# A change to a kernel

A Trainium2 kernel in Tile for eight cores. Each change is traced through the code before it is run; then its result is given, and at the end why.

## The inputs

From the reference program:

~~~python
D_MODEL = 1024
BATCH = 1
SEQ = 256
DEPTH = 2
HEAD_DIM = 64
N_ATTN_HEADS = D_MODEL // HEAD_DIM
N_DIFF_HEADS = N_ATTN_HEADS // 4
DIL_GROUPS = ((128, 1), (512, 4), (2048, 16))
HEADS_PER_DIL = (N_ATTN_HEADS - N_DIFF_HEADS) // len(DIL_GROUPS)
N_DIL_HEADS = HEADS_PER_DIL * len(DIL_GROUPS)
DIL_WIDTH = N_DIL_HEADS * HEAD_DIM
DIFF_QK_DIM = HEAD_DIM // 2
DIFF_QK_WIDTH = N_DIFF_HEADS * 2 * DIFF_QK_DIM
DIFF_V_WIDTH = N_DIFF_HEADS * HEAD_DIM
ATTN_IN_WIDTH = 3 * DIL_WIDTH + 2 * DIFF_QK_WIDTH + DIFF_V_WIDTH
ATTN_SPLITS = [DIL_WIDTH, 2 * DIL_WIDTH, 3 * DIL_WIDTH,
               3 * DIL_WIDTH + DIFF_QK_WIDTH, 3 * DIL_WIDTH + 2 * DIFF_QK_WIDTH]
BLOCK = 128
HGRN_HEADS = 8
HGRN_EXPAND = 128
HGRN_FORGET_DIM = HGRN_HEADS * HGRN_EXPAND
HGRN_VDIM = D_MODEL // HGRN_HEADS
HGRN_CHUNK = 64
HGRN_IN_WIDTH = 2 * HGRN_FORGET_DIM + 2 * D_MODEL
D_FF = 2816
N_EXPERTS = 8
TOP_K = 2
D_FF_EXPERT = 3584
N_EVEN = (DEPTH + 1) // 2
N_ODD = DEPTH // 2
def setup_float32(seed: int = 0) -> dict:
    key = jax.random.key(0)
    ks = iter(jax.random.split(key, 40))
    nrm = lambda shape, scale: jax.random.normal(next(ks), shape, F32) * scale
    gain = lambda shape: 1.0 + nrm(shape, 0.02)
    D, E, O = D_MODEL, N_EVEN, N_ODD
    return {
        "x": nrm((BATCH, SEQ, D), 1.0),
        "attn_norm": gain((E, D)),
        "attn_w_in": nrm((E, D, ATTN_IN_WIDTH), D ** -0.5),
        "dil_q_gain": gain((E, HEAD_DIM)),
        "dil_k_gain": gain((E, HEAD_DIM)),
        "diff_q_gain": gain((E, DIFF_QK_DIM)),
        "diff_k_gain": gain((E, DIFF_QK_DIM)),
        "diff_lambda_q1": nrm((E, DIFF_QK_DIM), 0.1),
        "diff_lambda_k1": nrm((E, DIFF_QK_DIM), 0.1),
        "diff_lambda_q2": nrm((E, DIFF_QK_DIM), 0.1),
        "diff_lambda_k2": nrm((E, DIFF_QK_DIM), 0.1),
        "diff_out_gain": gain((E, HEAD_DIM)),
        "attn_w_out": nrm((E, D, D), D ** -0.5),
        "ffn_norm": gain((E, D)),
        "ffn_w_gate": nrm((E, D, D_FF), D ** -0.5),
        "ffn_w_up": nrm((E, D, D_FF), D ** -0.5),
        "ffn_w_down": nrm((E, D_FF, D), D_FF ** -0.5),
        "hgrn_norm": gain((O, D)),
        "hgrn_w_in": nrm((O, D, HGRN_IN_WIDTH), D ** -0.5),
        "hgrn_lb_logits": nrm((DEPTH, HGRN_FORGET_DIM), 0.5),
        "hgrn_out_gain": gain((O, HGRN_VDIM)),
        "hgrn_w_out": nrm((O, D, D), D ** -0.5),
        "moe_norm": gain((O, D)),
        "moe_w_router": nrm((O, D, N_EXPERTS), D ** -0.5),
        "moe_w_gate": nrm((O, N_EXPERTS, D, D_FF_EXPERT), D ** -0.5),
        "moe_w_up": nrm((O, N_EXPERTS, D, D_FF_EXPERT), D ** -0.5),
        "moe_w_down": nrm((O, N_EXPERTS, D_FF_EXPERT, D), D_FF_EXPERT ** -0.5),
    }
def setup_float32(seed=0):
    import zlib
    import numpy as np
    out = dict(_drawn_inputs(seed))
    spreads = {}
    factors = {'dil_q_gain': 3.86,
     'dil_k_gain': 2.762,
     'diff_q_gain': 3.966,
     'diff_k_gain': 3.127,
     'diff_lambda_q1': 2.787,
     'diff_lambda_k1': 8.0,
     'diff_out_gain': 2.781,
     'hgrn_out_gain': 2.766,
     'ffn_norm': 3.067,
     'moe_norm': 3.418}
    for name, (base, spread) in spreads.items():
        noise = np.random.default_rng([zlib.crc32(name.encode()), seed]).standard_normal(out[name].shape)
        drawn = base * np.exp(spread * noise) if base else spread * noise
        out[name] = __import__('jax').numpy.asarray(drawn.astype(out[name].dtype))
    for name, factor in factors.items():
        out[name] = (out[name] * factor).astype(out[name].dtype)
    return out
def setup_inputs():
    return {k: jnp.asarray(v).astype(jnp.bfloat16) for k, v in setup_float32(0).items()}
~~~

## The kernel

This version passes the check below. Parts that the changes do not touch are left out, as marked.

~~~python
import contextlib
import math
import numpy as np
import ml_dtypes
import concourse.bass as bass
from concourse import mybir
from concourse.kernels.custom_comms.mesh import tile_mesh_allgather_device, tile_mesh_alltoall_device
F32 = mybir.dt.float32
F16 = mybir.dt.float16
BF = mybir.dt.bfloat16
I32 = mybir.dt.int32
U16 = mybir.dt.uint16
AF = mybir.ActivationFunctionType
ALU = mybir.AluOpType
AX = mybir.AxisListType
ALL = ("core_a", "core_b", "hbm")
RG = [list(range(8))]
EPS = 1e-6
LAM_INIT = 0.8 - 0.6 * math.exp(-0.3 * 0)
def input_shard_spec():
    return {
        "attn_w_out": (None, None, ALL),
# ... lines 23 to 34 left out
    }
def const_tables():
    c = np.zeros((128, 640), np.float32)
    p = np.arange(128)
# ... lines 39 to 69 left out
class Bump:
    def __init__(self, base, size):
        self.o, self.end = base, base + size
    def __call__(self, nbytes):
        o = self.o
        self.o += (nbytes + 31) // 32 * 32
        assert self.o <= self.end, (self.o, self.end)
        return o
SZ = {F32: 4, F16: 2, BF: 2, I32: 4}
def kernel(tc, ins, outs):
# ... lines 80 to 87 left out
    TOTAL = P_SZ + X_SZ + E1_SZ + E2_SZ + GU_SZ
# ... lines 89 to 93 left out
    with tc.sbuf_pool(name="sb", bufs=1) as pool, nc.allow_low_precision("fp16 activations"), nc.allow_non_contiguous_dma("weights"), contextlib.ExitStack() as es, tc.manual_schedule(engines={mybir.EngineType.PE, mybir.EngineType.Activation, mybir.EngineType.DVE, mybir.EngineType.SP}):
        def T(b, name, shape, dt):
            n = SZ[dt]
            for s in shape[1:]:
                n *= s
            return pool.tile(shape, dt, name=name, offset=b(n))
        idt = T(bP, "idt", [128, 128], BF)
        ctab = T(bP, "ctab", [128, 512], BF)
        id16 = T(bP, "id16", [128, 128], F16)
# ... lines 103 to 109 left out
        col = T(bP, "col", [128, 6], F32)
# ... lines 111 to 113 left out
        onesb = T(bP, "onesb", [128, 128], BF)
        ones32 = T(bP, "ones32", [128, 128], F32)
        hallA_off = bP.o
        hallA = T(bP, "hallA", [128, 8, 256], F16)
        hallB_off = bP.o
        hallB = T(bP, "hallB", [128, 8, 256], F16)
# ... lines 120 to 137 left out
        whi = T(bX, "whi", [128, 8, 4, 128], BF)
# ... lines 139 to 160 left out
        g.dma_start(out=blk[:], in_=blk_d[:, :])
        def colload(t, c, ap, p0, n):
            g.dma_start(out=t[p0:p0 + n, c:c + 1], in_=ap.rearrange("o d -> d o"))
        for t, nd, nf in ((gqb, "dil_q_gain", "diff_q_gain"), (gkb, "dil_k_gain", "diff_k_gain")):
# ... lines 165 to 180 left out
        probes = []
        def wload(out_, in_, probe, units=2):
            nc.sync.dma_start(out=out_, in_=in_)
            probes.append((probe, units))
            while sum(u for _, u in probes) >= 8:
                nc.sync.value_load(probes.pop(0)[0])
        wout = ins["attn_w_out"][0]
        for f in range(2):
            for g2 in range(2):
                b = f * 2 + g2
                q0 = g2 * 64
                wload(wo[q0:q0 + 64, :, f, :], wout[b * 256:(b + 1) * 256, :].rearrange("(h j) d -> j h d", h=4), wo[q0:q0 + 1, 3, f, 126:128].bitcast(I32))
        def kload(t, src, n):
            for h in range(4):
                wload(t[:, 2 * h:2 * h + 2, :], src.rearrange("(k p) f -> p k f", p=128)[:, 2 * h:2 * h + 2, :], t[0:1, 2 * h + 1, n - 2:n].bitcast(I32))
# ... lines 196 to 206 left out
        def load_gu(b):
            pair = []
            for j, src in enumerate((mg, mu)):
                t = pool.tile([128, 8, 512], BF, name=f"wgu{b}_{j}", offset=GU0 + (2 * b + j) * 8192)
                kload(t, src[:, b * 512:(b + 1) * 512], 512)
                pair.append(t)
            wgu.append(pair)
        wdn = [None] * 7
        def load_dn(b):
            off = E10 + b * 8192 if b < 6 else GU0
            t = pool.tile([128, 4, 1024], BF, name=f"wdn{b}", offset=off)
            for h in range(4):
                wload(t[:, h, :], md[b * 512 + h * 128:b * 512 + h * 128 + 128, :], t[0:1, h, 1022:1024].bitcast(I32))
            wdn[b] = t
# ... lines 221 to 232 left out
        wps = psW.tile([128, 256], F32, name="wps")
        def warm(n):
            for _ in range(n):
                nc.tensor.matmul(wps[:], lhsT=wz[:, 0:128], rhs=wz[:], start=True, stop=True)
        def table(func):
            s.activation(tdum[0:1, 1:2], tdum[0:1, 0:1], func)
        vhalf = v.partition_id() % 2
        table(AF.Sqrt)
        warm(11)
        with tc.psum_pool(name="psA", bufs=1, reuse_waits="tile") as ps:
# ... lines 243 to 258 left out
            for i in range(2):
                pt = ps.tile([128, 8, 128], BF, name=f"ptx{i}", tag=f"b{i}")
# ... lines 261 to 278 left out
            pq = [ps.tile([128, 128], F32, name=f"pq{f}", tag=("b2", "b6")[f]) for f in range(2)]
            pk = [ps.tile([128, 256], F32, name=f"pk{f}", tag=("b3", "b0")[f]) for f in range(2)]
            pv = ps.tile([128, 2, 256], F32, name="pv", tag="b4")
# ... lines 282 to 303 left out
            psn = ps.tile([128, 3, 8], F32, name="psn", tag="b5")
# ... lines 305 to 312 left out
            vlist = [(t, z, k) for t in range(2) for z in range(2) for k in range(8)]
            def vproj(n):
                for t, z, k in vlist[:n]:
                    nc.tensor.matmul(pv[:, t, :], lhsT=(hi, lo)[z][:, k, t * 128:(t + 1) * 128], rhs=wqkv[:, k, 8:12, :], start=k + z == 0, stop=k + z == 8)
                del vlist[:n]
# ... lines 318 to 341 left out
            pE = [ps.tile([128, 3, 128], F32, name=f"pE{f}", tag=("b1", "b5")[f]) for f in range(2)]
# ... lines 343 to 350 left out
            sA = ps.tile([128, 512], F32, name="sA", tag="b0")
            sB = ps.tile([128, 256], F32, name="sB", tag="b6")
            sD = [ps.tile([128, 256], F32, name=f"sD{i}", tag=f"b{2 + i}") for i in range(2)]
# ... lines 354 to 366 left out
            Z = T(bA, "Z", [128, 3], F32)
# ... lines 368 to 387 left out
            pp4 = [ps.tile([128, 2, 128], F32, name=f"ppt{b}", tag=("b5", "b1", "b6", "b2")[b]) for b in range(4)]
            PT = T(Bump(hi_off, 4096), "PT", [128, 8, 128], F32)
            pm = [ps.tile([128, 128], F32, name=f"pm{f}", tag=("b3", "b4")[f]) for f in range(2)]
            pm2 = [None]
            pd = ps.tile([128, 128], F32, name="pd", tag="b0")
# ... lines 393 to 395 left out
            def pvm(b):
                f, g2 = b // 2, b % 2
                if b == 2:
                    pm2[0] = ps.tile([128, 128], F32, name="pm2", tag="b2")
                for t in range(2):
                    nc.tensor.matmul((pm2[0] if b == 2 else pm[f])[g2 * 64:(g2 + 1) * 64, :], lhsT=vs[:, t, b * 64:(b + 1) * 64], rhs=PT[:, 2 * b + t, :], start=t == 0, stop=t == 1)
            def ptm(b):
                for t in range(2):
                    o = (0, 512, 256)[b] + t * 128
                    nc.tensor.matmul(pp4[b][:, t, :], lhsT=Pm[:, o:o + 128], rhs=dg[:], start=True, stop=True)
# ... lines 406 to 429 left out
        def send_h(ph_, gc, h, hall, ss_in):
# ... lines 431 to 433 left out
            pr = psS.tile([128, 2], F32, name="pssr", tag="prs")
# ... lines 435 to 437 left out
            with tc.collective(replica_groups=RG, shared_outs=[hall[:], ss_in[:]], sems=2, stream="b") as cc:
# ... lines 439 to 441 left out
                cc.wait_inc(cc.sems[1], i1, acquire=[hall[:]])
        def rstd_token(ss_in):
            v.tensor_reduce(rtok[:], ss_in[:].rearrange("p r t -> p t r"), AX.X, ALU.add)
            s.activation(rtok[:], rtok[:], AF.Sqrt, bias=epsc[:], scale=1.0 / 1024)
            v.reciprocal(rtok[:], rtok[:])
        def bcast_mm(ps_tile, col_, scr):
            v.tensor_copy(scr[:], col_[:].unsqueeze(2).to_broadcast([128, 2, 128]))
            for t in range(2):
                nc.tensor.matmul(ps_tile[:, t * 128:(t + 1) * 128], lhsT=scr[:, t, :], rhs=id32, start=True, stop=True)
# ... lines 451 to 456 left out
        rstd = T(bP, "rstd", [128, 256], F32)
        rtok = T(bP, "rtok", [128, 2], F32)
        rex = T(bP, "rex", [128, 2, 128], F32)
# ... lines 460 to 463 left out
        if True:
            with tc.psum_pool(name="psO", bufs=1, reuse_waits="tile") as ps:
                po = ps.tile([128, 256], F32, name="po")
# ... lines 467 to 476 left out
            with tc.psum_pool(name="psF", bufs=1, reuse_waits="tile") as ps:
                FT = [(0, 128), (128, 128), (256, 96)]
# ... lines 479 to 485 left out
                prs = psS.tile([128, 256], F32, name="prs", tag="prs")
                pgt = []
                for i, (f0, fn) in enumerate(FT):
                    pg = [ps.tile([128, 256], F32, name=f"pg{i}{j}", tag=f"g{2 * (i % 2) + j}") for j in range(2)]
# ... lines 490 to 502 left out
                pd2 = [ps.tile([128, 2, 256], F32, name=f"pd2{i}", tag=f"g{i}") for i in (2, 3, 0, 1)]
# ... lines 504 to 515 left out
                pr2 = ps.tile([128, 256], F32, name="pr2", tag="g0")
# ... lines 517 to 521 left out
            with tc.psum_pool(name="psH", bufs=1, reuse_waits="tile") as ps:
                bH = Bump(E10, E1_SZ)
                lbv = T(bP, "lbv", [128, 4], F32)
                lb, olb, nolb = lbv[:, 1:2], lbv[:, 2:3], lbv[:, 3:4]
                d0 = T(bH, "d0", [128, 8, 32], F32)
                d1 = T(bH, "d1", [128, 8, 32], F32)
                PTm = T(bH, "PTm", [128, 2, 64], F16)
                g.memset(d1[:], 0.0)
                g.memset(PTm[:], 0.0)
                v.tensor_tensor(lbv[:, 0:1], col[:, 5:6], col[:, 4:5], ALU.subtract)
                v.tensor_scalar(rex[:, 0, :], id32, col[:, 2:3], None, ALU.mult)
                pg2 = ps.tile([128, 128], F32, name="pg2", tag="t3")
                nc.tensor.matmul(pg2[:], lhsT=ones32[:], rhs=rex[:, 0, :], start=True, stop=True)
                v.tensor_copy(g2row[:], pg2[:])
                warm(6)
                rstd_token(ssA[1])
                table(AF.Sigmoid)
                prs = psS.tile([128, 256], F32, name="prs2", tag="prs")
                pp = {}
                for a in (1, 0, 2, 3):
                    if a == 2:
                        pvh = ps.tile([128, 2, 128], F32, name="pvh", tag="t1")
                        for t in range(2):
                            for k in range(8):
                                nc.tensor.matmul(pvh[:, t, :], lhsT=hallB[:, k, t * 128:(t + 1) * 128], rhs=whi[:, k, 2, :], start=k == 0, stop=k == 7)
                    else:
                        pp[a] = ps.tile([128, 256], F32, name=f"pp{a}", tag=f"pp{a}")
                        for k in range(8):
                            nc.tensor.matmul(pp[a][:], lhsT=whi[:, k, a, :], rhs=hallB[:, k, :], start=k == 0, stop=k == 7)
                    if a == 1:
                        bcast_mm(prs, rtok, rex)
                        s.activation(rstd[:], prs[:], AF.Copy)
                        s.activation(lb, lbv[:, 0:1], AF.Sigmoid)
                        v.tensor_scalar(olb, lb, -1.0, 1.0, ALU.mult, ALU.add)
                        v.tensor_scalar(nolb, lb, -1.0, None, ALU.add)
                warm(8)
                nrm = {a: T(bH, f"nrm{a}", [128, 256], F32) for a in (1, 0, 3)}
                sig = {a: T(bH, f"sig{a}", [128, 256], F32) for a in (1, 0, 3)}
                kk = T(bH, "kk", [128, 256], F32)
                qs = T(bH, "qs", [128, 256], F32)
                vh = T(bH, "vh", [128, 2, 128], F16)
                G = T(bH, "G", [128, 4, 2, 32], F32)
                R = T(bH, "R", [128, 4, 2, 32], F32)
                v.tensor_tensor(nrm[1][:], pp[1][:], rstd[:], ALU.mult)
                s.activation(sig[1][:], nrm[1][:], AF.Sigmoid)
                v.tensor_scalar(d0[:].rearrange("p a b -> p (a b)"), sig[1][:], olb, lb, ALU.mult, ALU.add)
                s.activation(kk[:], sig[1][:], AF.Identity, scale=nolb, bias=olb)
                v.tensor_copy(d1[:, :, 0:1], d0[:, :, 0:1])
                v.memset(d0[:, :, 0:1], 0.0)
                v.tensor_tensor_scan(G[:].rearrange("p a b c -> p (a b c)"), d0[:].rearrange("p a b -> p (a b)"), d1[:].rearrange("p a b -> p (a b)"), 0.0, ALU.mult, ALU.add)
                v.tensor_tensor(nrm[0][:], pp[0][:], rstd[:], ALU.mult)
                s.activation(sig[0][:], nrm[0][:], AF.Sigmoid)
                for t in range(2):
                    s.activation(vh[:, t, :], pvh[:, t, :], AF.Copy, scale=rtok[:, t:t + 1])
                v.reciprocal(R[:], G[:])
                g.tensor_tensor(qs[:], nrm[0][:], sig[0][:], ALU.mult)
                k4 = kk[:].rearrange("p (a b c) -> p a b c", a=4, b=2)
                q4 = qs[:].rearrange("p (a b c) -> p a b c", a=4, b=2)
                def bc(t, b):
                    return t[:, :, b, 31:32].to_broadcast([128, 4, 32])
                KT = T(bH, "KT", [128, 4, 2, 32], F32)
                QT = T(bH, "QT", [128, 4, 2, 32], F32)
                QE = T(bH, "QE", [128, 4, 2, 32], F16)
                KS = T(bH, "KS", [128, 4, 2, 32], F16)
                dec = T(bH, "dec", [128, 4], F32)
                g.tensor_tensor(QT[:], q4, G[:], ALU.mult)
                g.tensor_copy(QE[:, :, 0, :], QT[:, :, 0, :])
                g.tensor_tensor(QE[:, :, 1, :], QT[:, :, 1, :], bc(G, 0), ALU.mult)
                v.tensor_tensor(KT[:], k4, R[:], ALU.mult)
                v.tensor_tensor(dec[:], G[:, :, 0, 31], G[:, :, 1, 31], ALU.mult)
                v.tensor_tensor(KS[:, :, 0, :], KT[:, :, 0, :], dec[:].unsqueeze(2).to_broadcast([128, 4, 32]), ALU.mult)
                v.tensor_tensor(KS[:, :, 1, :], KT[:, :, 1, :], bc(G, 1), ALU.mult)
                v.tensor_tensor(KT[:, :, 0, :], KT[:, :, 0, :], bc(G, 0), ALU.mult)
                v.tensor_tensor(QT[:, :, 0, :], QT[:, :, 0, :], bc(R, 0), ALU.mult)
                psc2 = ps.tile([128, 2, 64], F32, name="psc2", tag="t2")
                KTf = KT[:].rearrange("p a b c -> p a (b c)")
                QTf = QT[:].rearrange("p a b c -> p a (b c)")
                QEf = QE[:].rearrange("p a b c -> p a (b c)")
                pks = ps.tile([128, 2, 128], F16, name="pks", tag="t3")
                for t in range(2):
                    nc.tensor.transpose(pks[:, t, :], KS[:].rearrange("p a b c -> p (a b c)")[:, t * 128:(t + 1) * 128], id16[:])
                for c in range(4):
                    nc.tensor.matmul(psc2[(c % 2) * 64:(c % 2) * 64 + 64, c // 2, :], lhsT=KTf[:, c, :], rhs=QTf[:, c, :], start=True, stop=True)
                kst = T(bH, "kst", [128, 2, 128], F16)
                s.activation(kst[:], pks[:], AF.Copy)
                v.copy_predicated(PTm[:], cmask.rearrange("p (a b) -> p a b", a=2).bitcast(U16), psc2[:])
                v.tensor_tensor(nrm[3][:], pp[3][:], rstd[:], ALU.mult)
                s.activation(sig[3][:], nrm[3][:], AF.Sigmoid)
                S16 = T(bH, "S16", [128, 3, 128], F16)
                S32 = T(bH, "S32", [128, 2, 128], F32)
                pka = ps.tile([128, 2, 128], F32, name="pka", tag="t1")
                pkb = ps.tile([128, 128], F32, name="pkb", tag="pp1")
                kvt = {0: pka[:, 0, :], 2: pka[:, 1, :], 1: pkb[:]}
                for c in (0, 1, 2):
                    r0 = (c % 2) * 64
                    nc.tensor.matmul(kvt[c], lhsT=kst[r0:r0 + 64, c // 2, :], rhs=vh[r0:r0 + 64, c // 2, :], start=True, stop=True)
                v.tensor_copy(S32[:, 0, :], kvt[0])
                s.activation(S16[:, 0, :], kvt[0], AF.Copy)
                v.scalar_tensor_tensor(S16[:, 1, :], S32[:, 0, :], dec[:, 1:2], kvt[1], ALU.mult, ALU.add)
                v.scalar_tensor_tensor(S32[:, 1, :], S32[:, 0, :], dec[:, 1:2], kvt[1], ALU.mult, ALU.add)
                v.scalar_tensor_tensor(S16[:, 2, :], S32[:, 1, :], dec[:, 2:3], kvt[2], ALU.mult, ALU.add)
                po2 = [ps.tile([128, 2, 64], F32, name=f"po{i}", tag=("pp0", "t2")[i]) for i in range(2)]
                so = T(bH, "so", [128, 256], F32)
                so4 = so[:].rearrange("p (a b c) -> p a b c", a=2, b=2)
                for c in (0, 2, 1, 3):
                    r0 = (c % 2) * 64
                    nc.tensor.matmul(po2[c % 2][:, c // 2, :], lhsT=vh[r0:r0 + 64, c // 2, :], rhs=PTm[r0:r0 + 64, c // 2, :], start=c < 2, stop=False)
                for c in (1, 2, 3):
                    nc.tensor.matmul(po2[c % 2][:, c // 2, :], lhsT=S16[:, c - 1, :], rhs=QEf[:, c, :], start=False, stop=c >= 2)
                table(AF.Sqrt)
                s.activation(so4[:, :, 0, :], po2[0][:], AF.Square)
                s.activation(so4[:, :, 1, :], po2[1][:], AF.Square)
                warm(8)
                pso = ps.tile([128, 2], F32, name="pso", tag="t1")
                for t in range(2):
                    nc.tensor.matmul(pso[:, t:t + 1], lhsT=so[:, t * 128:(t + 1) * 128], rhs=ones32[:, 0:1], start=True, stop=True)
                ro = T(bH, "ro", [128, 2], F32)
                s.activation(ro[:], pso[:], AF.Sqrt, bias=epsc[:], scale=1.0 / 128)
                sg = T(bH, "sg", [128, 256], F32)
                sg4, sig4 = (x_[:].rearrange("p (a b c) -> p a b c", a=2, b=2) for x_ in (sg, sig[3]))
                for i in range(2):
                    v.scalar_tensor_tensor(sg4[:, :, i, :], sig4[:, :, i, :], col[:, 3:4], po2[i][:], ALU.mult, ALU.mult)
                v.reciprocal(ro[:], ro[:])
                prb = ps.tile([128, 256], F32, name="prb", tag="pp1")
                bcast_mm(prb, ro, rex)
                os_ = T(bP, "os", [128, 256], F16)
                v.tensor_tensor(os_[:], sg[:], prb[:], ALU.mult)
                tile_mesh_allgather_device(tc, hallA[:], os_[:], "R p f -> S p R f", replica_groups=RG, stream="a")
                for b in (0, 1, 2, 3):
                    load_dn(b)
                ph = ps.tile([128, 256], F32, name="ph", tag="t1")
                phT = [ps.tile([128, 128], F32, name=f"phT{t}", tag=("t2", "t3")[t]) for t in range(2)]
                pl = ps.tile([128, 2, 8], F32, name="pl", tag="pp0")
                hgT = hgs[:].rearrange("p (t d) -> p t d", t=2)
                plw = T(bP, "plw", [128, 2, 8], F32)
                for t in range(2):
                    nc.tensor.matmul(phT[t][:], lhsT=hown[1][:, t * 128:(t + 1) * 128], rhs=id32, start=True, stop=False)
                nc.tensor.matmul(ph[:], lhsT=id32, rhs=hown[1][:], start=True, stop=False)
                def h2T(t):
                    for r in range(8):
                        nc.tensor.matmul(phT[t][:], lhsT=hallA[:, r, t * 128:(t + 1) * 128], rhs=who[:, r, :], start=False, stop=r == 7)
# ... lines 663 to 688 left out
            pgs = [ps.tile([128, 2, 256], F32, name=f"pgm{i}") for i in range(4)]
            if True:
# ... lines 691 to 697 left out
                pxr = [ps.tile([128, 2, 256], F32, name=f"pxr{i}", tag=f"r{i}") for i in range(2)]
                for p_ in pgs + pxr:
                    for j in range(2):
                        nc.tensor.matmul(p_[:, j, :], lhsT=wz[:, 0:128], rhs=wz[:], start=True, stop=True)
                warm(4)
                lg = mm[:, 0:16].rearrange("p (t e) -> p t e", t=2)
                v.tensor_reduce(mm[:, 0:16], L9[:].rearrange("p r f -> p f r"), AX.X, ALU.add)
                L = mm[:, 20:36].rearrange("p (a b) -> p a b", a=2)
                M8 = mm[:, 36:52].rearrange("p (a b) -> p a b", a=2)
                t16 = mm[:, 52:68].rearrange("p (a b) -> p a b", a=2)
                own, gate, rt, rtr = mm[:, 68:70], mm[:, 70:72], mm[:, 72:74], mm[:, 74:76]
                pos = mm[:, 76:79]
                v.tensor_tensor(t16, lg, par[:, 4:12].unsqueeze(1).to_broadcast([128, 2, 8]), ALU.mult)
                v.tensor_reduce(own, t16, AX.X, ALU.add)
                for t in range(2):
                    v.max(M8[:, t, :], lg[:, t, 0:8])
# ... lines 714 to 716 left out
                ppos = ps.tile([128, 4], F32, name="ppos", tag="tr")
                nc.tensor.matmul(ppos[:, 0:1], lhsT=triU, rhs=rtb[:, 0:1], start=True, stop=True)
                nc.tensor.matmul(ppos[:, 1:2], lhsT=onesb[:], rhs=rtb[:, 0:1], start=True, stop=False)
                nc.tensor.matmul(ppos[:, 1:2], lhsT=triU, rhs=rtb[:, 1:2], start=False, stop=True)
                nc.tensor.matmul(ppos[:, 2:3], lhsT=onesb[:], rhs=rtb[:, 0:1], start=True, stop=False)
                nc.tensor.matmul(ppos[:, 2:3], lhsT=onesb[:], rhs=rtb[:, 1:2], start=False, stop=True)
                v.tensor_copy(pos, ppos[:, 0:3])
                v.tensor_scalar(cnti[:], ppos[0:1, 2:3], 1.0, 256.0, ALU.max, ALU.min)
                for t in range(2):
                    v.tensor_scalar(sel[:, t, :], ctab[:, 128:384], pos[:, t:t + 1], rt[:, t:t + 1], ALU.is_equal, ALU.mult)
                rstd_token(ssA[0])
                table(AF.Silu)
                for t in range(2):
                    v.tensor_scalar(hb[:, t, :, :], hallT[:, t, :, :], rtok[:, t:t + 1], None, ALU.mult)
                nreg = nc.tensor.value_load(cnti[0:1, 0:1], min_val=1, max_val=256)
                sr = nc.tensor.shape_register(0)
                nc.tensor.move_shape([sr], [[(1, nreg)]])
                for k2 in range(4):
                    pxe = pxr[k2] if k2 < 2 else pgs[k2]
                    for j in range(2):
                        k = 2 * k2 + j
                        for t in range(2):
                            nc.tensor.matmul(pxe[:, j, :].shape_from_register(sr), lhsT=hb[:, t, k, :], rhs=sel[:, t, :].shape_from_register(sr), start=t == 0, stop=t == 1)
                    if k2 % 2 == 0:
                        v.tensor_copy(xe[k2][:], pxe[:])
# ... lines 742 to 751 left out
        if True:
            NB = 4
            silm = [T(bP, f"silm{i}", [128, 256], BF) for i in range(2)]
            for f in range(28):
                pg = pgs[f % NB]
                b, fo = f // 4, (f % 4) * 128
                for j in range(2):
                    for k in range(8):
                        nc.tensor.matmul(pg[:, j, :].shape_from_register(sr), lhsT=wgu[b][j][:, k, fo:fo + 128], rhs=xe[k // 2][:, k % 2, :].shape_from_register(sr), start=k == 0, stop=k == 7)
                s.activation(silm[f % 2][:], pg[:, 0, :], AF.Silu)
                v.tensor_tensor(hidm[:, f, :], silm[f % 2][:], pg[:, 1, :], ALU.mult)
                if f == 3:
                    load_dn(6)
                if f % 2 == 0 and f < 16:
                    v.tensor_scalar(idp[:, f // 2, :], idb, par[:, 4 + f // 2:5 + f // 2], None, ALU.mult)
            pst = ps.tile([128, 2, 256], BF, name="pst", tag="tr")
            for t in range(2):
# ... lines 769 to 771 left out
            PARTS = ((0, 1, 2, 3), (4, 5), (6, 7))
            bS = Bump(X0 + 14336, 4096)
            sndm = [T(bS, f"sndm{i}", [128, 8, 2, 16 * len(d_)], F16) for i, d_ in enumerate(PARTS)]
            bY = Bump(sel_off, 2048)
            yT = [T(bY, f"yT{i}", [128, 256], BF) for i in range(2)]
            ys = [T(bY, f"ys{i}", [128, 2, 128], BF) for i in range(2)]
            bR, bF = Bump(hallA_off, 4096), Bump(hallB_off, 4096)
            rcv = [T(bR, f"rcv{i}", [128, 8, 32 * len(d_)], F16) for i, d_ in enumerate(PARTS)]
            fin = [T(bF, f"fin{i}", [128, 2, 8, 16 * len(d_)], BF) for i, d_ in enumerate(PARTS)]
            fo_ = [T(bP, f"fo{i}", [128, 2, 16 * len(d_)], BF) for i, d_ in enumerate(PARTS)]
            PY = {}
            def down(ds, f0, f1):
                for f in range(f0, f1):
                    for d in ds:
                        nc.tensor.matmul(PY[d].shape_from_register(sr), lhsT=wdn[f // 4][:, f % 4, d * 128:(d + 1) * 128], rhs=hidm[:, f, :].shape_from_register(sr), start=f == 0, stop=f == 27)
            def copy_y(d):
                v.tensor_copy(yT[d % 2][:], PY[d])
            def slotmajor(d):
                ptr = ps.tile([128, 2, 128], BF, name="ptr", tag="tr")
                for st in range(2):
                    nc.tensor.transpose(ptr[:, st, :], yT[d % 2][:, st * 128:(st + 1) * 128], idb)
                s.activation(ys[d % 2][:], ptr[:], AF.Copy)
            def scatter(d):
                psc3 = pgs[2 + d % 2]
                for t in range(2):
                    o = psc3[:, 0, t * 128:(t + 1) * 128]
                    for st in range(2):
                        nc.tensor.matmul(o, lhsT=sg2[:, st, t * 128:(t + 1) * 128], rhs=ys[d % 2][:, st, :], start=st == 0, stop=False)
                    nc.tensor.matmul(o, lhsT=idp[:, d, :], rhs=h3t[:, t, :], start=False, stop=True)
                i = 0 if d < 4 else d // 2 - 1
                nj = 16 * len(PARTS[i])
                ns = 128 // nj
                s0 = (d - PARTS[i][0]) * ns
                s.activation(sndm[i][:, s0:s0 + ns, :, :].rearrange("p s t j -> p t s j"), psc3[:, 0, :].rearrange("p (t s j) -> p t s j", t=2, s=ns), AF.Copy)
            def send(i):
                tile_mesh_alltoall_device(tc, rcv[i][:], sndm[i][:].rearrange("p s t j -> p s (t j)"), replica_groups=RG, stream=f"x{i}")
            def finish(i):
                n = 32 * len(PARTS[i])
                pr3 = ps.tile([128, 128], F32, name="pr3", tag=f"r{i % 2}")
                for r in range(8):
                    nc.tensor.matmul(pr3[:, 0:n], lhsT=id16[:], rhs=rcv[i][:, r, :], start=r == 0, stop=r == 7)
                v.tensor_copy(fo_[i][:].rearrange("p t j -> p (t j)"), pr3[:, 0:n])
                tile_mesh_allgather_device(tc, fin[i][:], fo_[i][:], "R p t j -> S p t R j", replica_groups=RG, stream=f"y{i}")
                c0, c1 = PARTS[i][0] * 128, (PARTS[i][-1] + 1) * 128
                nc.sync.dma_start(out=out[0].rearrange("(t p) d -> p t d", p=128)[:, :, c0:c1], in_=fin[i][:].rearrange("p t r j -> p t (r j)"))
            for d in range(4):
                PY[d] = (pgs + pxr)[(0, 1, 4, 5)[d]][:, 0, :]
            down(range(4), 0, 24)
            for d in range(4):
                down((d,), 24, 28)
                copy_y(d)
                if d >= 1:
                    slotmajor(d - 1)
                if d >= 2:
                    scatter(d - 2)
            for d in range(4, 8):
                PY[d] = pgs[d % 2][:, 0, :]
                down((d,), 0, 28)
                copy_y(d)
                slotmajor(d - 1)
                scatter(d - 2)
                if d == 5:
                    send(0)
                if d == 7:
                    send(1)
            slotmajor(7)
            scatter(6)
            scatter(7)
            send(2)
            for i in range(3):
# ... lines 842 to 844 left out
~~~

## The check

Each version is built for the chip and then run in the instruction-level simulator with its race detector on. The run must end, and the outputs must be finite and agree with the reference within bounds. A version can fail by a data race, a semaphore race, a deadlock, NaN or inf, wrong values, a read of memory that it has not written, or a refusal by the build. The simulator fills memory that was never written with NaN and refuses most reads of bytes that still belong to an earlier tile. Tile gives a tile its slot at its first write; tiles of one tag take their slots in the order in which the code first writes them, while other ready work may be reordered; a deadlock over slots is found when the kernel is built. The race detector takes semaphore waits and drains, with what follows from them, as order. Queue order serves between TensorE's matmuls and transposes, except in the row-tile case below; on another engine it does not order a compute instruction's write after an earlier compute instruction's read, whatever the distance. It also counts as data races, when nothing orders them, two engines on one PSUM bank and 32-partition quadrant, reads included; two matmuls from different row tiles of one tiling mode into one bank and quadrant; and two Pool instructions in which different Q7 cores both read or both write the same 16 partitions, the cores being counted from each operand's start partition. A wait on an engine's compute instruction covers its earlier compute instructions. Most reads of SBUF or PSUM bytes last written under another tensor's name are refused, padding included.

## Change 1, to the kernel above

~~~diff
--- before.py
+++ after.py
@@ -533,47 +533,50 @@
                 pg2 = ps.tile([128, 128], F32, name="pg2", tag="t3")
                 nc.tensor.matmul(pg2[:], lhsT=ones32[:], rhs=rex[:, 0, :], start=True, stop=True)
                 v.tensor_copy(g2row[:], pg2[:])
-                warm(6)
+                warm(8)
                 rstd_token(ssA[1])
                 table(AF.Sigmoid)
+                s.activation(lb, lbv[:, 0:1], AF.Sigmoid)
                 prs = psS.tile([128, 256], F32, name="prs2", tag="prs")
-                pp = {}
-                for a in (1, 0, 2, 3):
-                    if a == 2:
-                        pvh = ps.tile([128, 2, 128], F32, name="pvh", tag="t1")
-                        for t in range(2):
-                            for k in range(8):
-                                nc.tensor.matmul(pvh[:, t, :], lhsT=hallB[:, k, t * 128:(t + 1) * 128], rhs=whi[:, k, 2, :], start=k == 0, stop=k == 7)
-                    else:
-                        pp[a] = ps.tile([128, 256], F32, name=f"pp{a}", tag=f"pp{a}")
-                        for k in range(8):
-                            nc.tensor.matmul(pp[a][:], lhsT=whi[:, k, a, :], rhs=hallB[:, k, :], start=k == 0, stop=k == 7)
-                    if a == 1:
-                        bcast_mm(prs, rtok, rex)
-                        s.activation(rstd[:], prs[:], AF.Copy)
-                        s.activation(lb, lbv[:, 0:1], AF.Sigmoid)
-                        v.tensor_scalar(olb, lb, -1.0, 1.0, ALU.mult, ALU.add)
-                        v.tensor_scalar(nolb, lb, -1.0, None, ALU.add)
-                warm(8)
+                pp = {a: ps.tile([128, 256], F32, name=f"pp{a}", tag=f"pp{a}") for a in (1, 0, 3)}
+                raw = {a: T(bH, f"raw{a}", [128, 256], F32) for a in (1, 0, 3)}
                 nrm = {a: T(bH, f"nrm{a}", [128, 256], F32) for a in (1, 0, 3)}
                 sig = {a: T(bH, f"sig{a}", [128, 256], F32) for a in (1, 0, 3)}
+                def proj(a):
+                    for k in range(8):
+                        nc.tensor.matmul(pp[a][:], lhsT=whi[:, k, a, :], rhs=hallB[:, k, :], start=k == 0, stop=k == 7)
+                proj(1)
+                bcast_mm(prs, rtok, rex)
+                v.tensor_copy(raw[1][:], pp[1][:])
+                v.tensor_scalar(olb, lb, -1.0, 1.0, ALU.mult, ALU.add)
+                v.tensor_scalar(nolb, lb, -1.0, None, ALU.add)
+                s.activation(rstd[:], prs[:], AF.Copy)
+                v.tensor_tensor(nrm[1][:], raw[1][:], prs[:], ALU.mult)
+                proj(0)
+                pvh = ps.tile([128, 2, 128], F32, name="pvh", tag="t1")
+                for t in range(2):
+                    for k in range(8):
+                        nc.tensor.matmul(pvh[:, t, :], lhsT=hallB[:, k, t * 128:(t + 1) * 128], rhs=whi[:, k, 2, :], start=k == 0, stop=k == 7)
+                proj(3)
+                warm(8)
                 kk = T(bH, "kk", [128, 256], F32)
                 qs = T(bH, "qs", [128, 256], F32)
                 vh = T(bH, "vh", [128, 2, 128], F16)
                 G = T(bH, "G", [128, 4, 2, 32], F32)
                 R = T(bH, "R", [128, 4, 2, 32], F32)
-                v.tensor_tensor(nrm[1][:], pp[1][:], rstd[:], ALU.mult)
                 s.activation(sig[1][:], nrm[1][:], AF.Sigmoid)
+                s1 = sig[1][:].rearrange("p (a b) -> p a b", a=8)
+                s.activation(d1[:, :, 0:1], s1[:, :, 0:1], AF.Identity, scale=olb, bias=lb)
                 v.tensor_scalar(d0[:].rearrange("p a b -> p (a b)"), sig[1][:], olb, lb, ALU.mult, ALU.add)
+                v.memset(d0[:, :, 0:1], 0.0)
+                s.activation(raw[0][:], pp[0][:], AF.Copy)
+                g.tensor_tensor(nrm[0][:], raw[0][:], rstd[:], ALU.mult)
+                v.tensor_tensor_scan(G[:].rearrange("p a b c -> p (a b c)"), d0[:].rearrange("p a b -> p (a b)"), d1[:].rearrange("p a b -> p (a b)"), 0.0, ALU.mult, ALU.add)
+                for t in range(2):
+                    s.activation(vh[:, t, :], pvh[:, t, :], AF.Copy, scale=rtok[:, t:t + 1])
                 s.activation(kk[:], sig[1][:], AF.Identity, scale=nolb, bias=olb)
-                v.tensor_copy(d1[:, :, 0:1], d0[:, :, 0:1])
-                v.memset(d0[:, :, 0:1], 0.0)
-                v.tensor_tensor_scan(G[:].rearrange("p a b c -> p (a b c)"), d0[:].rearrange("p a b -> p (a b)"), d1[:].rearrange("p a b -> p (a b)"), 0.0, ALU.mult, ALU.add)
-                v.tensor_tensor(nrm[0][:], pp[0][:], rstd[:], ALU.mult)
                 s.activation(sig[0][:], nrm[0][:], AF.Sigmoid)
-                for t in range(2):
-                    s.activation(vh[:, t, :], pvh[:, t, :], AF.Copy, scale=rtok[:, t:t + 1])
-                v.reciprocal(R[:], G[:])
+                s.activation(raw[3][:], pp[3][:], AF.Copy)
                 g.tensor_tensor(qs[:], nrm[0][:], sig[0][:], ALU.mult)
                 k4 = kk[:].rearrange("p (a b c) -> p a b c", a=4, b=2)
                 q4 = qs[:].rearrange("p (a b c) -> p a b c", a=4, b=2)
@@ -582,21 +585,28 @@
                 KT = T(bH, "KT", [128, 4, 2, 32], F32)
                 QT = T(bH, "QT", [128, 4, 2, 32], F32)
                 QE = T(bH, "QE", [128, 4, 2, 32], F16)
+                QV = T(bH, "QV", [128, 3, 64], F16)
                 KS = T(bH, "KS", [128, 4, 2, 32], F16)
-                dec = T(bH, "dec", [128, 4], F32)
+                dec2 = T(bH, "dec2", [128, 4, 2], F32)
+                dd = T(bH, "dd", [128, 1], F32)
+                KTf = KT[:].rearrange("p a b c -> p a (b c)")
+                QTf = QT[:].rearrange("p a b c -> p a (b c)")
+                QEf = QE[:].rearrange("p a b c -> p a (b c)")
+                v.tensor_tensor(dec2[:, :, 0], G[:, :, 0, 31], G[:, :, 1, 31], ALU.mult)
+                v.tensor_copy(dec2[:, :, 1], G[:, :, 1, 31])
+                v.reciprocal(R[:], G[:])
+                v.tensor_tensor(dd[:], dec2[:, 1, 0:1], dec2[:, 2, 0:1], ALU.mult)
                 g.tensor_tensor(QT[:], q4, G[:], ALU.mult)
                 g.tensor_copy(QE[:, :, 0, :], QT[:, :, 0, :])
                 g.tensor_tensor(QE[:, :, 1, :], QT[:, :, 1, :], bc(G, 0), ALU.mult)
+                g.tensor_tensor(QT[:, :, 0, :], QT[:, :, 0, :], bc(R, 0), ALU.mult)
+                for i, (c, sc_) in enumerate(((2, dec2[:, 1, 0:1]), (3, dec2[:, 2, 0:1]), (3, dd[:]))):
+                    g.tensor_tensor(QV[:, i, :], QEf[:, c, :], sc_.to_broadcast([128, 64]), ALU.mult)
+                g.tensor_tensor(nrm[3][:], raw[3][:], rstd[:], ALU.mult)
                 v.tensor_tensor(KT[:], k4, R[:], ALU.mult)
-                v.tensor_tensor(dec[:], G[:, :, 0, 31], G[:, :, 1, 31], ALU.mult)
-                v.tensor_tensor(KS[:, :, 0, :], KT[:, :, 0, :], dec[:].unsqueeze(2).to_broadcast([128, 4, 32]), ALU.mult)
-                v.tensor_tensor(KS[:, :, 1, :], KT[:, :, 1, :], bc(G, 1), ALU.mult)
+                v.tensor_tensor(KS[:].rearrange("p a b c -> p (a b) c"), KT[:].rearrange("p a b c -> p (a b) c"), dec2[:].rearrange("p a b -> p (a b)").unsqueeze(2).to_broadcast([128, 8, 32]), ALU.mult)
                 v.tensor_tensor(KT[:, :, 0, :], KT[:, :, 0, :], bc(G, 0), ALU.mult)
-                v.tensor_tensor(QT[:, :, 0, :], QT[:, :, 0, :], bc(R, 0), ALU.mult)
                 psc2 = ps.tile([128, 2, 64], F32, name="psc2", tag="t2")
-                KTf = KT[:].rearrange("p a b c -> p a (b c)")
-                QTf = QT[:].rearrange("p a b c -> p a (b c)")
-                QEf = QE[:].rearrange("p a b c -> p a (b c)")
                 pks = ps.tile([128, 2, 128], F16, name="pks", tag="t3")
                 for t in range(2):
                     nc.tensor.transpose(pks[:, t, :], KS[:].rearrange("p a b c -> p (a b c)")[:, t * 128:(t + 1) * 128], id16[:])
@@ -604,46 +614,42 @@
                     nc.tensor.matmul(psc2[(c % 2) * 64:(c % 2) * 64 + 64, c // 2, :], lhsT=KTf[:, c, :], rhs=QTf[:, c, :], start=True, stop=True)
                 kst = T(bH, "kst", [128, 2, 128], F16)
                 s.activation(kst[:], pks[:], AF.Copy)
+                s.activation(sig[3][:], nrm[3][:], AF.Sigmoid)
                 v.copy_predicated(PTm[:], cmask.rearrange("p (a b) -> p a b", a=2).bitcast(U16), psc2[:])
-                v.tensor_tensor(nrm[3][:], pp[3][:], rstd[:], ALU.mult)
-                s.activation(sig[3][:], nrm[3][:], AF.Sigmoid)
                 S16 = T(bH, "S16", [128, 3, 128], F16)
-                S32 = T(bH, "S32", [128, 2, 128], F32)
                 pka = ps.tile([128, 2, 128], F32, name="pka", tag="t1")
                 pkb = ps.tile([128, 128], F32, name="pkb", tag="pp1")
-                kvt = {0: pka[:, 0, :], 2: pka[:, 1, :], 1: pkb[:]}
-                for c in (0, 1, 2):
+                kvt = {0: pka[:, 0, :], 1: pka[:, 1, :], 2: pkb[:]}
+                for c in (0, 2, 1):
                     r0 = (c % 2) * 64
                     nc.tensor.matmul(kvt[c], lhsT=kst[r0:r0 + 64, c // 2, :], rhs=vh[r0:r0 + 64, c // 2, :], start=True, stop=True)
-                v.tensor_copy(S32[:, 0, :], kvt[0])
-                s.activation(S16[:, 0, :], kvt[0], AF.Copy)
-                v.scalar_tensor_tensor(S16[:, 1, :], S32[:, 0, :], dec[:, 1:2], kvt[1], ALU.mult, ALU.add)
-                v.scalar_tensor_tensor(S32[:, 1, :], S32[:, 0, :], dec[:, 1:2], kvt[1], ALU.mult, ALU.add)
-                v.scalar_tensor_tensor(S16[:, 2, :], S32[:, 1, :], dec[:, 2:3], kvt[2], ALU.mult, ALU.add)
+                v.tensor_copy(S16[:, 2, :], pkb[:])
+                s.activation(S16[:, 0:2, :], pka[:], AF.Copy)
+                table(AF.Sqrt)
                 po2 = [ps.tile([128, 2, 64], F32, name=f"po{i}", tag=("pp0", "t2")[i]) for i in range(2)]
-                so = T(bH, "so", [128, 256], F32)
+                so = T(bH, "so", [128, 256], BF)
                 so4 = so[:].rearrange("p (a b c) -> p a b c", a=2, b=2)
                 for c in (0, 2, 1, 3):
                     r0 = (c % 2) * 64
                     nc.tensor.matmul(po2[c % 2][:, c // 2, :], lhsT=vh[r0:r0 + 64, c // 2, :], rhs=PTm[r0:r0 + 64, c // 2, :], start=c < 2, stop=False)
-                for c in (1, 2, 3):
-                    nc.tensor.matmul(po2[c % 2][:, c // 2, :], lhsT=S16[:, c - 1, :], rhs=QEf[:, c, :], start=False, stop=c >= 2)
-                table(AF.Sqrt)
+                for c, kv, qe in ((1, 0, QEf[:, 1, :]), (2, 1, QEf[:, 2, :]), (2, 0, QV[:, 0, :]), (3, 2, QEf[:, 3, :]), (3, 1, QV[:, 1, :]), (3, 0, QV[:, 2, :])):
+                    nc.tensor.matmul(po2[c % 2][:, c // 2, :], lhsT=S16[:, kv, :], rhs=qe, start=False, stop=kv == 0 and c >= 2)
                 s.activation(so4[:, :, 0, :], po2[0][:], AF.Square)
                 s.activation(so4[:, :, 1, :], po2[1][:], AF.Square)
-                warm(8)
+                warm(3)
                 pso = ps.tile([128, 2], F32, name="pso", tag="t1")
                 for t in range(2):
-                    nc.tensor.matmul(pso[:, t:t + 1], lhsT=so[:, t * 128:(t + 1) * 128], rhs=ones32[:, 0:1], start=True, stop=True)
+                    nc.tensor.matmul(pso[:, t:t + 1], lhsT=so[:, t * 128:(t + 1) * 128], rhs=onesb[:, 0:1], start=True, stop=True)
+                warm(4)
                 ro = T(bH, "ro", [128, 2], F32)
                 s.activation(ro[:], pso[:], AF.Sqrt, bias=epsc[:], scale=1.0 / 128)
                 sg = T(bH, "sg", [128, 256], F32)
                 sg4, sig4 = (x_[:].rearrange("p (a b c) -> p a b c", a=2, b=2) for x_ in (sg, sig[3]))
-                for i in range(2):
-                    v.scalar_tensor_tensor(sg4[:, :, i, :], sig4[:, :, i, :], col[:, 3:4], po2[i][:], ALU.mult, ALU.mult)
                 v.reciprocal(ro[:], ro[:])
                 prb = ps.tile([128, 256], F32, name="prb", tag="pp1")
                 bcast_mm(prb, ro, rex)
+                for i in range(2):
+                    v.scalar_tensor_tensor(sg4[:, :, i, :], sig4[:, :, i, :], col[:, 3:4], po2[i][:], ALU.mult, ALU.mult)
                 os_ = T(bP, "os", [128, 256], F16)
                 v.tensor_tensor(os_[:], sg[:], prb[:], ALU.mult)
                 tile_mesh_allgather_device(tc, hallA[:], os_[:], "R p f -> S p R f", replica_groups=RG, stream="a")
@@ -699,7 +705,6 @@
                 for p_ in pgs + pxr:
                     for j in range(2):
                         nc.tensor.matmul(p_[:, j, :], lhsT=wz[:, 0:128], rhs=wz[:], start=True, stop=True)
-                warm(4)
                 lg = mm[:, 0:16].rearrange("p (t e) -> p t e", t=2)
                 v.tensor_reduce(mm[:, 0:16], L9[:].rearrange("p r f -> p f r"), AX.X, ALU.add)
                 L = mm[:, 20:36].rearrange("p (a b) -> p a b", a=2)
@@ -722,6 +727,7 @@
                 nc.tensor.matmul(ppos[:, 2:3], lhsT=onesb[:], rhs=rtb[:, 1:2], start=False, stop=True)
                 v.tensor_copy(pos, ppos[:, 0:3])
                 v.tensor_scalar(cnti[:], ppos[0:1, 2:3], 1.0, 256.0, ALU.max, ALU.min)
+                warm(8)
                 for t in range(2):
                     v.tensor_scalar(sel[:, t, :], ctab[:, 128:384], pos[:, t:t + 1], rt[:, t:t + 1], ALU.is_equal, ALU.mult)
                 rstd_token(ssA[0])
@@ -762,6 +768,7 @@
                 v.tensor_tensor(hidm[:, f, :], silm[f % 2][:], pg[:, 1, :], ALU.mult)
                 if f == 3:
                     load_dn(6)
+                    nc.tensor.matmul(wps[:, 0:8], lhsT=id16[:], rhs=hallA[:, 0, 0:8], start=True, stop=True)
                 if f % 2 == 0 and f < 16:
                     v.tensor_scalar(idp[:, f // 2, :], idb, par[:, 4 + f // 2:5 + f // 2], None, ALU.mult)
             pst = ps.tile([128, 2, 256], BF, name="pst", tag="tr")
@@ -783,7 +790,7 @@
             def down(ds, f0, f1):
                 for f in range(f0, f1):
                     for d in ds:
-                        nc.tensor.matmul(PY[d].shape_from_register(sr), lhsT=wdn[f // 4][:, f % 4, d * 128:(d + 1) * 128], rhs=hidm[:, f, :].shape_from_register(sr), start=f == 0, stop=f == 27)
+                        nc.tensor.matmul(PY[d].shape_from_register(sr), lhsT=wdn[f // 4][:, f % 4, d * 128:(d + 1) * 128], rhs=hidm[:, f, :].shape_from_register(sr), start=f == 0 and d % 2 == 0, stop=f == 27 and d % 2 == 1)
             def copy_y(d):
                 v.tensor_copy(yT[d % 2][:], PY[d])
             def slotmajor(d):
@@ -807,29 +814,25 @@
                 tile_mesh_alltoall_device(tc, rcv[i][:], sndm[i][:].rearrange("p s t j -> p s (t j)"), replica_groups=RG, stream=f"x{i}")
             def finish(i):
                 n = 32 * len(PARTS[i])
-                pr3 = ps.tile([128, 128], F32, name="pr3", tag=f"r{i % 2}")
+                pr3 = ps.tile([128, 128], F32, name="pr3", tag="tr")
                 for r in range(8):
                     nc.tensor.matmul(pr3[:, 0:n], lhsT=id16[:], rhs=rcv[i][:, r, :], start=r == 0, stop=r == 7)
                 v.tensor_copy(fo_[i][:].rearrange("p t j -> p (t j)"), pr3[:, 0:n])
                 tile_mesh_allgather_device(tc, fin[i][:], fo_[i][:], "R p t j -> S p t R j", replica_groups=RG, stream=f"y{i}")
                 c0, c1 = PARTS[i][0] * 128, (PARTS[i][-1] + 1) * 128
                 nc.sync.dma_start(out=out[0].rearrange("(t p) d -> p t d", p=128)[:, :, c0:c1], in_=fin[i][:].rearrange("p t r j -> p t (r j)"))
-            for d in range(4):
-                PY[d] = (pgs + pxr)[(0, 1, 4, 5)[d]][:, 0, :]
-            down(range(4), 0, 24)
-            for d in range(4):
-                down((d,), 24, 28)
+            acc = [pgs[0], pgs[1], pxr[0], pxr[1]]
+            for d in range(8):
+                PY[d] = acc[d // 2][:, d % 2, :]
+            down(range(8), 0, 27)
+            for d in range(0, 8, 2):
+                down((d, d + 1), 27, 28)
+            for d in range(8):
                 copy_y(d)
                 if d >= 1:
                     slotmajor(d - 1)
                 if d >= 2:
                     scatter(d - 2)
-            for d in range(4, 8):
-                PY[d] = pgs[d % 2][:, 0, :]
-                down((d,), 0, 28)
-                copy_y(d)
-                slotmajor(d - 1)
-                scatter(d - 2)
                 if d == 5:
                     send(0)
                 if d == 7:
~~~

### Trace

1. The hunks in order.
 - HGRN head: `warm(8)`; the sigmoid for `lb` moves up; `proj` replaces the loop over `a`. New tiles are `raw[1,0,3]` (1 KiB per partition each, in `bH`); tags `pp1`, `pp0`, `pp3`, `t1` and `prs` are kept. `nrm[1]` reads `prs`; `nrm[0]` and `nrm[3]` move to Pool; `d1` column 0 comes from ScalarE.
 - Decay part: `dec` becomes `dec2` [128,4,2]; `dd` and `QV` [128,3,64] are new; `KS` is one instruction; the scaling of `QT` moves to Pool.
 - State part: `S32` goes; `kvt` is remapped over `pka` (tag `t1`) and `pkb` (tag `pp1`), with order (0, 2, 1); six S16 matmuls replace three; `so` becomes BF with `onesb`.
 - Routing: one `warm(4)` is removed and one `warm(8)` added.
 - Expert loop: at `f == 3` a matmul reads `hallA` into `wps`.
 - Down: eight accumulators in four banks, one start per bank; `pr3` moves to tag `tr`.

2. `prs` has two readers: `s.activation(rstd[:], prs[:], AF.Copy)` and `v.tensor_tensor(nrm[1][:], raw[1][:], prs[:], ALU.mult)`. Can they meet in one bank? The Trainium skill's PSUM page counts ScalarE-read against VectorE-read as a collision. Tile orders every same-bank pair of two engines within a tensor, so the second waits for the first. The VectorE operation has one PSUM input, `raw[1]` being in SBUF. This pair closes.

3. Gate values. `d1[:, :, 0:1]` becomes `olb*sig + lb`, the value the old copy took from `d0`. The `g.memset(d1[:], 0.0)` comes earlier on another engine, and Tile tracks the overlap. `d0` is then zeroed in column 0 before the scan. The first trip of each 32-block gives 0*state + d1, as before. `lb` is written before `olb` and `nolb`, and `lbv[:, 0:1]` is written by `v.tensor_tensor` above. The Pool operations read only SBUF. The copies out of PSUM into `raw` are made by VectorE and ScalarE.

4. Decay algebra. `dec2[:, a, 0]` is G0end*G1end and `dec2[:, a, 1]` is G1end, so the single `KS` instruction gives block 0 the old `dec` and block 1 the old `bc(G, 1)`. It reads `KT` before block 0 of `KT` is scaled, as it must. `QT` block 0 is scaled by R after both `QE` writes have read what they need, and `R` is written before. `QV` rows 0, 1, 2 are Q2*d1, Q3*d2 and Q3*d1*d2. Chunk 3 sums kv2*Q3 + kv1*d2*Q3 + kv0*d1*d2*Q3, which is the old recurrence unrolled. The values agree apart from rounding.

5. The state matmuls. The new lines are `kvt = {0: pka[:, 0, :], 1: pka[:, 1, :], 2: pkb[:]}` and `for c in (0, 2, 1): r0 = (c % 2) * 64`, each with `lhsT=kst[r0:r0 + 64, c // 2, :]`.
 - c = 0: r0 = 0, K = 64, row tile 0, output `pka` columns 0..127, bank of `t1`, all four quadrants (M = 128).
 - c = 2: r0 = 0, row tile 0, output `pkb`, bank of `pp1`.
 - c = 1: r0 = 64, K = 64, row tile 64, output `pka` columns 128..255, bank of `t1`, all four quadrants.
 The `pka` tile is 2*128*4 = 1024 bytes, half a bank, so both halves share one bank. Thus c = 0 and c = 1 are matmuls from different row tiles of one 64-row mode into one bank and the same quadrants. Before the change, `pka` held c = 0 and c = 2 (both at row 0), and `pkb` held c = 1 alone.

6. Does something order c = 0 before c = 1? Queue order does not serve across these row tiles. The Trainium skill's PSUM page says that two TensorE writes from different row tiles of one tiling mode into one bank and quadrant raise the collision, and leaves their synchronization to software. Tile gives two TensorE instructions queue order only. The waits between them need listing. `kst` is one activation over both halves, waited for at c = 0. `vh` was written by ScalarE before `kst`, so that wait covers it. For c = 2, the slot of `pkb` waits at most on the reader of `pp1`, the `raw[1]` copy, which took place long before c = 0 and does not depend on it. For c = 1, `pka` already holds its slot. No wait on the completion of c = 0, and no drain, stands before c = 1.

7. Does c = 2 in the middle help? It shares row tile 0 with c = 0, so it follows c = 0 in the queue, but c = 1 is on the other row tile and is not ordered after c = 2 either. The interposed matmul puts distance between the two writes, not a wait. The evacuation `s.activation(S16[:, 0:2, :], pka[:], AF.Copy)` comes after all three and orders nothing among them. The suspicion leads to a race.

8. `po2` for comparison: c = 0, 2 at row 0 go to `po2[0]`, and c = 1, 3 at row 64 go to `po2[1]`, in separate tags `pp0` and `t2`. The following S16 matmuls have K = 128, a different mode. `start=c < 2` clears each bank once; c = 2 and c = 3 find clear bits and overwrite, and the later ones add. `stop` has no effect on the bits. This part is sound.

9. Down accumulators. `acc = [pgs[0], pgs[1], pxr[0], pxr[1]]`, each 2*256*4 = 2048 bytes, a whole bank. At f = 0, d = 0 starts and clears the bank's bits; d = 1 has start False and overwrites its own columns; d = 2 starts the next bank, and so on. At f = 13 every d adds. At f = 27 the pairs end with d odd. Columns past `nreg` keep the zeros of the `wz` matmuls (assuming `wz` is zero; its fill is not printed), as these banks are only written through the same `sr` width. `copy_y(0)` comes after d = 1's last matmul in program order, so bank tracking orders it. `scatter` uses `pgs[2]` and `pgs[3]`, disjoint from `acc`. At d = 5 `scatter(3)` precedes `send(0)`; at d = 7 `scatter(5)` precedes `send(1)`.

10. `pr3` on `tr` follows `ptr`, whose last reader is the `ys` copy of `slotmajor(7)`, before any `finish`. No slot cycle arises. The matmul on `hallA` at f = 3 reads bytes that the allgather of `os_` wrote under that name; `rcv` is first written later. Lines 663 to 688 are left out, so an intervening alias there cannot be excluded, but none is printed. Its `wps` output is written only by TensorE in the printed code.

11. Space: `raw` adds 3072 bytes to `bH` and `QV` 384, while the loss of `S32` (1024) and the halving of `so` (512) give some back. The `bH` tiles come to about 22 KiB, while `load_dn` places 8 KiB tiles from the same base; the value of `E1_SZ` is not printed.

12. Weighing: the algebra, accumulator flags and tags hold. The certain fault is step 5: `pka` receives c = 0 from row tile 0 and c = 1 from row tile 64 with no wait between them on any schedule, which the check counts as a data race. The forecast is a data race at the state matmuls.

Verdict before the run: it fails with a data race (chance of passing: 9 in 100).

### Result

The version failed with a data race.

~~~text
concourse.bass_interp.WorkerRaceCondition: Worker process crashed during simulation: 1 (exit code 1), 2 (exit code 1), 3 (exit code 1), 4 (exit code 1), 5 (exit code 1), 6 (exit code 1), 7 (exit code 1), 8 (exit code 1)
Worker 1 raised bass_rust.PsumBankConflict: PSUM bank conflict (core 0): PE WRITE(pka_1171) and the earlier PE WRITE(pka_1171) both use PSUM bank 6, partitions 0-31, and nothing orders them: the earlier instruction is PE instruction #697 and engine PE is only synchronized with PE instructions through #691. PSUM collision: two Tensor Engine matmuls from different row tiles (stationary operands at SBUF partitions 0 and 64, tiling mode 64x128) write the same PSUM bank quadrant (partitions 0-127 and 0-127) without ordering. The PE array runs different row tiles of one tiling mode concurrently; on  [cut]
Prior Instruction I-1173 :  PE Matmult out=[dt.float32@pka_1171_set:[[256, 128], [1, 128]]] in=[dt.float16@vh_1120_set:[[256, 64], [1, 128]], dt.float16@kst_1166_set:[[256, 64], [1, 128]]] start_tensor_calc=True stop_tensor_calc=True tile_size=(64, 128) tile_position=(0, 0) ldweights=False  layer=timed_kernel
Current Instruction I-1175 :  PE Matmult out=[dt.float32@pka_1171_set+128:[[256, 128], [1, 128]]] in=[dt.float16@vh_1120_set+16384:[[256, 64], [1, 128]], dt.float16@kst_1166_set+16384:[[256, 64], [1, 128]]] start_tensor_calc=True stop_tensor_calc=True tile_size=(64, 128) tile_position=(64, 0) ldweights=False  update:S[PE_88]++1 layer=timed_kernel
Prior Instruction Traceback:
File "kernel.py", line 625, in kernel
nc.tensor.matmul(kvt[c], lhsT=kst[r0:r0 + 64, c // 2, :], rhs=vh[r0:r0 + 64, c // 2, :], start=True, stop=True)
~~~

## Trying a fix

Step 5 found this fault. The message's I-1173 is c = 0 at `tile_position=(0, 0)`, and I-1175 is c = 1 at `(64, 0)`, into `pka_1171` at offset 128. Both write bank 6, with PE synchronized only through #691, before #697. The bank needs a single row tile.

~~~diff
--- before.py
+++ after.py
@@ -620,5 +620,5 @@
                 pka = ps.tile([128, 2, 128], F32, name="pka", tag="t1")
                 pkb = ps.tile([128, 128], F32, name="pkb", tag="pp1")
-                kvt = {0: pka[:, 0, :], 1: pka[:, 1, :], 2: pkb[:]}
+                kvt = {0: pka[:, 0, :], 2: pka[:, 1, :], 1: pkb[:]}
                 for c in (0, 2, 1):
                     r0 = (c % 2) * 64
@@ -633,5 +633,5 @@
                     r0 = (c % 2) * 64
                     nc.tensor.matmul(po2[c % 2][:, c // 2, :], lhsT=vh[r0:r0 + 64, c // 2, :], rhs=PTm[r0:r0 + 64, c // 2, :], start=c < 2, stop=False)
-                for c, kv, qe in ((1, 0, QEf[:, 1, :]), (2, 1, QEf[:, 2, :]), (2, 0, QV[:, 0, :]), (3, 2, QEf[:, 3, :]), (3, 1, QV[:, 1, :]), (3, 0, QV[:, 2, :])):
+                for c, kv, qe in ((1, 0, QEf[:, 1, :]), (2, 2, QEf[:, 2, :]), (2, 0, QV[:, 0, :]), (3, 1, QEf[:, 3, :]), (3, 2, QV[:, 1, :]), (3, 0, QV[:, 2, :])):
                     nc.tensor.matmul(po2[c % 2][:, c // 2, :], lhsT=S16[:, kv, :], rhs=qe, start=False, stop=kv == 0 and c >= 2)
                 s.activation(so4[:, :, 0, :], po2[0][:], AF.Square)
~~~

`pka` now takes c = 0 and c = 2, both from row tile 0, where queue order serves; c = 1 alone writes `pkb`. The two evacuations stay, so `S16` slots 0, 1 and 2 hold states 0, 2 and 1, and the new indices pair each with its old query. No tile or byte is added. The remaining risk lies behind the first stop: the eight accumulators, the aliases in left-out lines, and rounding ahead of the router. These looked sound, so a pass is likelier. Chance of passing: 82 in 100.

The patched version passed the check.

The run confirms that the version with both hunks passes; neither hunk ran alone, and the patched version was not run on a chip. The patch cures the fault without an added wait, giving up only the change's remapping of `kvt`. In the try, "The bank needs a single row tile" is too strong: a wait between the two writes would also do. `po2` already keeps its row tiles apart, so no other printed place needs mending.

## Why change 1 failed

The deciding rule, in the Trainium skill's PSUM page, is that TensorE queue order does not serve across row tiles of one tiling mode on one bank and quadrant.

The kernel before the change was protected by its mapping: `pka` held chunks 0 and 2, both on row tile 0, and `pkb` held chunk 1 alone.

A chip may be exposed as well: the page reports error 1004 on trn2 for such writes at four or more columns, and these write 128. How much of the overlap remains with chunk 2 between is not run.

The trace in hindsight. Steps 5 to 7 decided it and hold. The message names the pair that step 5 gave and the missing order of steps 6 and 7, with chunk 2 issued between. Step 9 assumed that `wz` holds zeros, step 10 could not see lines 663 to 688, and step 11 lacked the value of `E1_SZ`. The patched version keeps the printed code of all three, so those doubts ended in no reported failure. The trace named no second fault, and the run of the patched version showed none.

To carry over. When matmuls whose K is small enough for row tiling are given new output tiles, list row tile, PSUM bank and quadrants for each. Check that two different row tiles of one tiling mode never write one bank and quadrant without a wait or drain that orders them, even with another matmul issued between them.
